# A change to a kernel

A Trainium2 kernel in Tile. Each change is traced through the code before it is run; then its result is given, and at the end why.

## The inputs

From the reference program:

~~~python
D_MODEL = 1024
BATCH = 1
SEQ = 256
DEPTH = 2
GRID_W = 64
CTX_LEN = 256
EPS = 1e-6
ROPE_BASE = 10000.0
N_MOD = 9
N_MOD_CTX_LAST = 5
N_BRANCH = 4
BRANCH_W = 512
FFN_HIDDEN = 2816
MLA_HEADS = 4
MLA_NOPE = 128
MLA_ROPE = 64
MLA_V = 128
MLA_Q_RANK = 256
MLA_KV_RANK = 256
MLA_BLOCK = 128
HY_W = 512
HY_EMB = 33
HY_FILT = 64
HY_SHORT = 3
HY_FAST_PCT = 0.3
HY_SLOW_PCT = 1.5
HY_TARGET = 1e-2
S5_W = 512
S5_H = 16
S5_G = S5_W // S5_H
S5_P = 64
NA_HEADS = 8
NA_DIM = 64
NA_WIN_R = 8
NA_WIN_C = 16
IN_SPLITS = (MLA_KV_RANK, MLA_ROPE, NA_HEADS * NA_DIM, NA_HEADS * NA_DIM, S5_W,
             MLA_Q_RANK, NA_HEADS * NA_DIM, 3 * HY_W, N_BRANCH * D_MODEL)
N_KV_SIDE = 5
N_IN = sum(IN_SPLITS)
N_CTX_COLS = sum(IN_SPLITS[:N_KV_SIDE])
kernel_name = 'hybrid_mla_hyena_s5_natten_block'
~~~

The reference program's inputs, by name, type and shape:

~~~text
x: float32 [1, 256, 1024]
c: float32 [1, 1024]
ctx: float32 [1, 256, 1024]
c_ctx: float32 [1024]
w_mod: float32 [2, 1024, 9216]
b_mod: float32 [2, 9216]
norm_g: float32 [2, 6, 1024]
ffn_w_in: float32 [2, 2, 1024, 5632]
ffn_w_out: float32 [2, 2, 2816, 1024]
w_in: float32 [2, 1024, 8256]
mla_g_q: float32 [2, 256]
mla_g_kv: float32 [2, 256]
mla_w_uq: float32 [2, 256, 4, 192]
mla_w_ukv: float32 [2, 256, 4, 256]
na_rpb: float32 [2, 8, 15, 31]
hy_conv_w: float32 [2, 3, 1536]
hy_conv_b: float32 [2, 1536]
hy_bias: float32 [2, 512]
hy_w1: float32 [2, 33, 64]
hy_b1: float32 [2, 64]
hy_freq1: float32 [2, 64]
hy_w2: float32 [2, 64, 64]
hy_b2: float32 [2, 64]
hy_freq2: float32 [2, 64]
hy_w3: float32 [2, 64, 1024]
s5_lam_re: float32 [2, 2, 32, 64]
s5_lam_im: float32 [2, 2, 32, 64]
s5_log_dt: float32 [2, 2, 32]
s5_b_re: float32 [2, 2, 32, 64, 16]
s5_b_im: float32 [2, 2, 32, 64, 16]
s5_c_re: float32 [2, 2, 32, 16, 64]
s5_c_im: float32 [2, 2, 32, 16, 64]
s5_d: float32 [2, 512]
s5_w_glu: float32 [2, 512, 1024]
s5_b_glu: float32 [2, 1024]
w_branch: float32 [2, 4, 512, 1024]
w_out: float32 [2, 1024, 1024]
~~~

## The kernel

This version passes the check below. Parts that the changes do not touch are left out, as marked.

~~~python
import math
from contextlib import ExitStack
import numpy as np
import concourse.bass as bass
import concourse.tile as tile
from concourse import mybir
from concourse.masks import make_identity
F32 = mybir.dt.float32
F32R = mybir.dt.float32r
BF16 = mybir.dt.bfloat16
AF = mybir.ActivationFunctionType
ALU = mybir.AluOpType
AX = mybir.AxisListType
P = 128
D = 1024
KT = 8
L = 2
NF = 22
NTOK = 512
EPS = 1e-6
EBASE = float(np.float32(np.e))
RMS_D = 32.0
Z_CKV, Z_KR, Z_NK, Z_U, Z_CQ, Z_NQ, Z_HY, Z_GATE = 0, 2, 3, 7, 11, 13, 17, 29
def _rope_swap():
    i = np.arange(64).reshape(2, 2, 16)
    return i[:, ::-1, :].reshape(64)
def _constants():
    f32 = np.float32
# ... lines 29 to 33 left out
    fwd = np.stack([cf, -sf], 0).reshape(2, 2, P, 256).transpose(2, 0, 1, 3)
    inv = np.stack([cf.T, -sf.T], 0).reshape(2, 2, P, 256).transpose(2, 0, 1, 3) / 256.0
# ... lines 36 to 45 left out
    c["decay"] = np.exp(-t01 * deltas).astype(f32).reshape(2, P, 512).transpose(1, 0, 2)
# ... lines 47 to 51 left out
    cos = np.stack([cs, cs], 2).reshape(256, 64).T
    sin = np.stack([-sn, sn], 2).reshape(256, 64).T
# ... lines 54 to 60 left out
    e = np.zeros((4, 32, 16), f32)
    e[:, :16] = np.eye(16)
    c["eye16"] = e.reshape(P, 16)
    return c
NFIN = 6
RAW0 = 16
WPF = 2
OW = 1.0
JB = 8
def layout(i):
    i = {k: np.asarray(v) for k, v in i.items()}
    o = {}
    o["ctx"] = i["ctx"].reshape(2, P, D)
    o["x"] = i["x"].reshape(2, P, D)
# ... lines 75 to 80 stand in the diff
    o["fin"] = i["ffn_w_in"].reshape(L, 2, KT, P, 2, NF, P).transpose(0, 1, 5, 4, 3, 2, 6)
    def outw(w, nk):
        s = w.shape[:-2]
        ns = len(s)
        r = w.reshape(s + (nk, P, 2, 512))
        na = (nk - NFIN) // 2
        a = r[..., : 2 * na, :, :, :].reshape(s + (na, 2, P, 2, 512))
        pre = tuple(range(ns))
        a = a.transpose(pre + (ns + 3, ns, ns + 2, ns + 1, ns + 4))
        b = w.reshape(s + (nk, P, D))[..., nk - NFIN :, :, :]
        return a, b
    o["foa"], o["fob"] = outw(i["ffn_w_out"], NF)
    o["woa"], o["wob"] = outw(i["w_out"], KT)
# ... lines 94 to 100 left out
    o["winf"] = fm.reshape(L, KT, P, 61, P).transpose(0, 3, 2, 1, 4)
    o["winv"] = part(3).reshape(L, 2, 4, P, 2, 256).transpose(0, 4, 1, 3, 2, 5)
    o["gq"] = i["mla_g_q"].reshape(L, 2, P).transpose(0, 2, 1)
    o["gkv"] = i["mla_g_kv"].reshape(L, 2, P).transpose(0, 2, 1)
    uq = i["mla_w_uq"]
    uq = np.concatenate([uq, uq[..., 128 + _rope_swap()]], -1)
    o["wuq"] = uq.reshape(L, 2, P, 2, 2, 256).transpose(0, 3, 2, 1, 4, 5)
    o["wukv"] = i["mla_w_ukv"].reshape(L, 2, P, 2, 2, 256).transpose(0, 3, 2, 1, 4, 5)
# ... lines 109 to 112 left out
    o["rpb"] = i["na_rpb"][:, :, dr, dc].reshape(L, 4, 2, 2, P, 256).transpose(0, 1, 4, 2, 3, 5)
    o["cw"] = i["hy_conv_w"].reshape(L, 3, 12, P).transpose(0, 3, 2, 1)
    o["cb"] = i["hy_conv_b"].reshape(L, 12, P).transpose(0, 2, 1)
    o["hyd"] = i["hy_bias"].reshape(L, 1, 512)
    o["hw1"], o["hw2"], o["hw3"] = i["hy_w1"], i["hy_w2"], i["hy_w3"]
    o["hv"] = np.stack([i["hy_b1"], i["hy_freq1"], i["hy_b2"], i["hy_freq2"]], -1)
    def sp(a):
        return a.reshape(L, 2, 2, 8, 2, 64).transpose(4, 5, 0, 3, 1, 2).reshape(P, 64)
    dt = np.broadcast_to(i["s5_log_dt"][..., None], (L, 2, 32, 64))
    o["s5p"] = np.stack([sp(i["s5_lam_re"]), sp(i["s5_lam_im"]), sp(dt)], 1)
    def bp(a):
        return a.reshape(L, 2, 2, 8, 2, 64, 16).transpose(0, 3, 4, 5, 1, 2, 6)
    def cp(a):
        return a.reshape(L, 2, 2, 8, 2, 16, 64).transpose(0, 3, 4, 6, 1, 2, 5)
    o["s5bc"] = np.stack(
        [bp(i["s5_b_re"]), bp(i["s5_b_im"]), cp(i["s5_c_re"]), cp(i["s5_c_im"])], 4
    ).reshape(L, 8, P, 4, 64)
    d = i["s5_d"].reshape(L, 2, 8, 2, 16)
    d = np.concatenate([d, d], -1)
    o["s5d"] = d.transpose(1, 3, 4, 0, 2).reshape(P, L, 8)
    o["wglu"] = i["s5_w_glu"].reshape(L, 4, P, 2, 4, P).transpose(0, 4, 2, 1, 3, 5)
    o["bglu"] = i["s5_b_glu"].reshape(L, 8, P).transpose(0, 2, 1)
    o["wbr"] = i["w_branch"].reshape(L, 4, 4, P, 4, 256).transpose(0, 1, 4, 3, 2, 5)
    o.update(_constants())
    return {k: np.ascontiguousarray(v) for k, v in o.items()}
def build(tc, A):
    nc = tc.nc
    V, S, G, T = nc.vector, nc.scalar, nc.gpsimd, nc.tensor
    st = ExitStack()
    PS = bass.MemoryType.PSUM
    def pool(stack, name, bufs=1, space=None, side=None):
        if space is None:
            return stack.enter_context(tc.tile_pool(name=name, bufs=bufs, side=side, reuse_waits="tile"))
        return stack.enter_context(tc.tile_pool(name=name, bufs=bufs, space=space))
    def dma(o, i):
        return nc.sync.dma_start(o, i)
    def after(*ins):
        stack = ExitStack()
        for i in ins:
            stack.enter_context(tc.issue_after(i.ins))
        return stack
    with st, tc.manual_schedule(engines={mybir.EngineType.PE}):
        cp = pool(st, "cp")
        hp = pool(st, "hp")
        wp = pool(st, "wp", 3)
        rp = pool(st, "rp", 4)
        sp = pool(st, "sp", 2)
        psa = pool(st, "psa", 4, PS)
        psy = pool(st, "psy", 4, PS)
        dp = pool(st, "dp", 1, bass.MemoryType.DRAM)
        ident = cp.tile([P, P], F32, name="ident")
        make_identity(nc, ident)
        mhalf = cp.tile([P, 4], F32, name="mhalf")
        V.memset(mhalf, -0.5)
        ones = cp.tile([P, 1], F32, name="ones")
# ... lines 168 to 177 left out
        mark = {}
        def wchunk(src, shape, place=None):
            w = rp.tile(shape, F32, tag="raw", name="raw")
            dma(w, src)
            wh = place() if place else wp.tile(shape, F32R, tag="wh", name="wh")
            wl = place() if place else wp.tile(shape, F32R, tag="wl", name="wl")
            mark["wh"] = S.activation(wh, w, AF.Copy)
            mark["wl"] = V.tensor_tensor(wl, w, wh.bitcast(F32), op=ALU.subtract)
            return wh, wl
# ... lines 187 to 192 left out
        def split(hi, lo, src, scale=1.0):
            S.activation(hi, src, AF.Copy, scale=scale)
# ... lines 195 to 198 left out
        def rstd(ss0, ss1, n, w=1):
# ... lines 200 to 205 left out
            mark["pool"] = G.tensor_tensor(r[:, :w], v[:, :w], mhalf[:, :w], op=ALU.pow)
            return r
        md = [cp.tile([P, 2, 72], F32, name=f"md{l}") for l in range(L)]
        ngt = [cp.tile([P, 6, KT], F32, name=f"ng{l}") for l in range(L)]
        bmt = [cp.tile([P, 72], F32, name=f"bm{l}") for l in range(L)]
        for l in range(L):
            dma(ngt[l], A["ng"][l])
            dma(bmt[l], A["bmod"][l])
        def mod_steps(l, js, act, raw=None):
            if callable(act):
                act = act()
            for j in js:
                ss = [1] if l == 1 and j >= 5 else [0, 1]
                for k in range(KT):
                    w = raw() if raw else rp.tile([P, D], F32, tag="raw", name="raw")
# ... lines 221 to 223 left out
                    for s in ss if both else [1]:
# ... lines 225 to 227 left out
                        V.scalar_tensor_tensor(
                            jk, w, 0.5, act[s], op0=ALU.mult, op1=ALU.mult, accum_out=md[l][:, s, c : c + 1]
                        )
                    if not both and (0 in ss or k % 2):
                        s = ss[0]
                        G.tensor_tensor(w, w, act[s], op=ALU.mult)
                        S.activation(w, w, AF.Copy, scale=0.5, accum_out=md[l][:, s, c : c + 1])
                    n = 4 if raw else KT
                    if (k + 1) % n == 0:
                        for s in ss:
                            m = md[l][:, s, c + 1 - n : c + 1]
                            V.tensor_tensor(m, m, bmt[l][:, c + 1 - n : c + 1], op=ALU.add)
                    yield
        def mod_flow(l, js, act, raw=None):
# ... lines 242 to 244 left out
            ws, back = {}, []
            def load(n):
                if n < len(tiles):
                    j, k = tiles[n]
                    ws[n] = raw() if raw else rp.tile([P, D], F32, tag="raw", name="raw")
                    (G.dma_start if raw else dma)(ws[n], A["wmod"][l, j, k])
            def finish():
                while back:
                    back.pop(0)()
            def sums(w, s, c):
                with after(mark["wh"]):
                    S.activation(w, w, AF.Copy, scale=0.5, accum_out=md[l][:, s, c : c + 1])
            def bias(j, ss):
                for s in ss:
                    m = md[l][:, s, j * KT : (j + 1) * KT]
                    V.tensor_tensor(m, m, bmt[l][:, j * KT : (j + 1) * KT], op=ALU.add)
            if raw:
                load(0)
                yield
            for n, (j, k) in enumerate(tiles):
                finish()
                if not raw:
                    load(n)
                c = j * KT + k
                w = ws.pop(n)
                ss = [1] if l == 1 and j >= 5 else [0, 1]
                both = l == 0 and j >= JB
                fast = ss if both else [1]
                slow = [s for s in ss if s not in fast]
                for s in fast:
                    jk = sp.tile([P, D], BF16, tag="sq", name="jk", bufs=1)
                    with after(mark["wl"]):
                        V.scalar_tensor_tensor(
                            jk, w, 0.5, act[s], op0=ALU.mult, op1=ALU.mult, accum_out=md[l][:, s, c : c + 1]
                        )
                for s in slow:
                    G.tensor_tensor(w, w, act[s], op=ALU.mult)
                    back.append(lambda w=w, s=s, c=c: sums(w, s, c))
                if k == KT - 1:
                    back.append(lambda j=j, ss=ss: bias(j, ss))
                if raw:
# ... lines 286 to 291 stand in the diff
        def pre_coeff(l, base, gi, streams):
            a = cp.tile([P, 2, KT], F32, tag="pa", name="pa", bufs=2)
            for s in streams:
                V.scalar_tensor_tensor(
                    a[:, s], md[l][:, s, (base + 1) * KT : (base + 2) * KT], 1.0, ngt[l][:, gi], op0=ALU.add, op1=ALU.mult
                )
                V.tensor_scalar(a[:, s], a[:, s], RMS_D, None, op0=ALU.mult)
            return lambda s, k: (a[:, s, k : k + 1], md[l][:, s, base * KT + k : base * KT + k + 1])
        def gate_rows(l, base, gi, fac, streams):
            gr = cp.tile([P, 2, D], F32, tag="grow", name="grow", bufs=1)
            gc = cp.tile([P, 2, KT], F32, tag="gc", name="gc", bufs=2)
            for s in streams:
                V.scalar_tensor_tensor(
                    gc[:, s], md[l][:, s, (base + 2) * KT : (base + 3) * KT], fac * RMS_D, ngt[l][:, gi], op0=ALU.mult, op1=ALU.mult
                )
            s0, n = streams[0], len(streams)
            ps = psy.tile([P, 512], F32, tag="py", name="psg")
            T.transpose(ps[: n * KT, :P], gc[:, s0:].rearrange("p s k -> p (s k)"), ident)
            gs = sp.tile([P, 512], F32, tag="t", name="gs")[:, :P]
            S.activation(gs[: n * KT], ps[: n * KT, :P], AF.Copy)
            gd = dp.tile([1, 2 * D], F32, tag="gd", name="gd", bufs=2)
            dma(gd[:, : n * D].rearrange("o (k p) -> (o k) p", p=P), gs[: n * KT])
            dma(gr[:, s0:].rearrange("p s d -> p (s d)"), gd[:, : n * D].to_broadcast([P, n * D]))
            return gr
        def new_h():
            hh = hp.tile([P, KT, NTOK], F32R, tag="hh", name="hh")
            hl = hp.tile([P, KT, NTOK], F32R, tag="hl", name="hl")
# ... lines 319 to 322 left out
        def norm_rows(xr, ss):
            r = rstd(ss[:, 0:1], ss[:, 1:2], D)
            xn = [sp.tile([P, 512], F32, tag="xn", name="xn", bufs=4) for _ in range(2)]
            mark["xn"] = V.tensor_scalar(xn[0], xr[:, :512], r[:, :1], None, op0=ALU.mult)
            S.activation(xn[1], xr[:, 512:], AF.Copy, scale=r[:, :1])
            return xn
        def norm_turn(xn, hfs=(0, 1)):
            pts = {}
            for hf in hfs:
                pts[hf] = (psy if hf else psa).tile([P, 512], F32, tag="py" if hf else "pa", name="pt")
# ... lines 333 to 336 left out
        def norm_cols(pts, t, coeff, h, hfs=(0, 1), swap=0):
            s = t // 2
            hh, hl = h
            c = slice(t * P, (t + 1) * P)
            for hf in hfs:
# ... lines 342 to 349 left out
                ks = slice(hf * 4, hf * 4 + 4)
                if hf == swap:
                    V.tensor_copy(hh[:, ks, c], h3)
                else:
                    mark["act"] = S.activation(hh[:, ks, c], h3, AF.Copy)
                mark["dve"] = V.tensor_tensor(hl[:, ks, c], h3, hh[:, ks, c].bitcast(F32), op=ALU.subtract)
        def boundary(m, ys, xr, nxt):
# ... lines 357 to 359 left out
            for d in range(2):
                mark["ssq"] = sumsq(ss, d, ys[d])
                tt.append(sp.tile([P, 512], F32, tag="t", name="tt"))
# ... lines 363 to 365 left out
            for d in range(2):
                dd = slice(d * 512, (d + 1) * 512)
                mark["stt"] = V.scalar_tensor_tensor(xr[:, dd], tt[d], r[:, :1], xr[:, dd], op0=ALU.mult, op1=ALU.add)
# ... lines 369 to 378 left out
            def turn(hfs=(0, 1)):
                if not box:
                    box.append(norm_turn(xn))
                norm_cols(box[0], m, nxt["coeff"], nxt["h"], hfs)
            return turn
        def outproj(lhs, nk, wa, wb, toks, nxt, xpool2, place, step=lambda w: None):
# ... lines 385 to 394 left out
            for d in range(2):
                for m in toks:
                    pl, tg = (psy, "py") if d == 0 else (psa, "pa")
                    ys[m][d] = pl.tile([P, 512], F32, tag=tg, name="y")
                for c in range(na):
                    wh, wl = wchunk(wa[d, c], [P, 2, 512])
                    for j in range(2):
                        for m in toks:
                            om(m, d, 2 * c + j, wh[:, j], wl[:, j])
# ... lines 404 to 406 left out
            for i, m in enumerate(toks):
                xr = (xpool2() if i < 2 else xp).tile([P, D], F32, tag="xr", name="xr", bufs=2)
                dma(xr, nxt["src"][m])
                for d in range(2):
                    dd = slice(d * 512, (d + 1) * 512)
# ... lines 412 to 415 left out
                late.append(boundary(m, ys[m], xr, nxt))
            if nxt["out"] is not None:
                return []
            if len(toks) == 2:
                with after(mark["ssq"], mark["stt"]):
                    late[0]([0])
                with after(mark["xn"]):
# ... lines 423 to 426 left out
        LAT, CTX = slice(256, 512), slice(0, 256)
# ... lines 428 to 435 left out
        def unit(l, i, h, f, ab, cs_all):
            hh, hl = h
            box, done, joint_ = [], {}, [False]
            def run(cs, upto=KT):
                if not box:
                    box.append(wchunk(A["fin"][l, i, f, ab], [P, KT, P]))
                    box.append(None)
# ... lines 443 to 447 left out
                if box[1] is None:
                    box[1] = psa.tile([P, 512], F32, tag="pa", name="pin")
                (wh, wl), ps = box
                mm3(ps[:, c], [(wh[:, k], wl[:, k], hh[:, k, c], hl[:, k, c]) for k in range(k0, upto)], k0 == 0, upto == KT and not (joint and c is LAT))
# ... lines 452 to 455 left out
        def ffn(l, i, h, late, toks, nxt, gp, step, rows, fill, begun=(), xpool2=None):
            g = []
            begun = list(begun)
            cs_all = slice(min(toks) * P, NTOK)
            def new_unit(f, ab):
                return begun.pop(0) if begun else unit(l, i, h, f, ab, cs_all)
            def gate(f, ps):
# ... lines 463 to 468 left out
                g.append((gg[:, 0], gg[:, 1]))
            for f in range(NF):
                u = [new_unit(f, ab) for ab in range(2)]
                if late and f == 0:
                    u2 = [new_unit(1, ab) for ab in range(2)]
                    pss = []
                    def keep(v):
                        def run(cs):
                            ps = v(cs)
                            if cs is CTX:
                                pss.append(ps)
# ... lines 480 to 494 left out
            def lhs(kt, m):
                ms = slice(m * P, (m + 1) * P)
# ... lines 497 to 507 left out
        def act_load():
            a = [xp.tile([P, D], F32, tag="xr", name="act") for _ in range(2)]
            for s in range(2):
                dma(a[s], actd[s].to_broadcast([P, D]))
# ... lines 512 to 516 left out
        def ahead(stack, gp, name, slices):
# ... lines 518 to 521 left out
            gen = s5_tables(E, L - 1, slices, tabd, sds, tq, lambda: psy.tile([P, 512], F32, tag="py", name="pn"))
# ... lines 523 to 533 left out
        def stepper(gens, total, skip=0):
            todo = [g for g, _ in gens]
            rate = sum(c for _, c in gens) / total
            state = {"credit": 0.0, "skip": skip}
            def step(weight):
                if state["skip"]:
                    state["skip"] -= 1
                    return
                state["credit"] += rate * weight
                while todo and state["credit"] > 1e-6:
                    try:
                        next(todo[0])
                        state["credit"] -= 1.0
                    except StopIteration:
                        todo.pop(0)
            return step
        class Gates:
            def __init__(self, stack, name, before=None):
                self.stack, self.name, self.before, self.pools = stack, name, before or {}, []
            def __call__(self, i):
                while len(self.pools) <= i:
                    n = len(self.pools)
                    if n in self.before:
# ... lines 557 to 567 stand in the diff
                V.scalar_tensor_tensor(acf, acg, 1.0, acf, op0=ALU.add, op1=ALU.mult)
                for s in range(2):
                    for hf in range(2):
                        ps = psa.tile([P, 512], F32, tag="pa", name="psr")
                        for j in range(4):
                            T.matmul(
                                ps[:, j * P : (j + 1) * P],
                                lhsT=acf[:, s, hf * 4 + j : hf * 4 + j + 1].to_broadcast([P, P]),
                                rhs=ident,
                                start=True,
                                stop=True,
                            )
                        S.activation(act[s][:, hf * 512 : (hf + 1) * 512], ps, AF.Copy)
                    dma(actd[s], act[s][0:1])
                xs0, xn0, pt0 = {}, {}, {}
                for t in TALL:
                    xs0[t] = tp.tile([P, D], F32, name=f"x0_{t}")
                raw0 = lambda: tp.tile([P, D], F32, tag="raw0", name="raw0", bufs=RAW0)
                ms0 = mod_steps(0, [0], act, raw0)
                pm = [psy.tile([P, 512], F32, tag="py", name="pm1") for _ in range(2)]
                def rows0(t, load=True):
                    if load:
# ... lines 590 to 594 left out
                row = tp.tile([2, D], F32, name="mrow")
                ca = cp.tile([P, 2, KT], F32, tag="pa", name="pa", bufs=2)
                co = lambda s, k: (ca[:, s, k : k + 1], md[0][:, s, k : k + 1])
                h = new_h()
                begun = [unit(0, 0, h, f, ab, slice(0, NTOK)) for f, ab in ((0, 0), (0, 1), (1, 0))]
                late = []
                def ctx_cols(t):
                    norm_cols(norm_turn(xn0[t], [0]), t, co, h, [0])
                    late.append(lambda: norm_cols(norm_turn(xn0[t], [1]), t, co, h, [1], t % 2))
# ... lines 604 to 614 left out
                for hf in range(2):
                    hs = slice(hf * 512, (hf + 1) * 512)
                    kc = slice(KT + hf * 4, KT + hf * 4 + 4)
                    for q in range(4):
                        next(ms0)
                        w = raw0()
                        mark["sp"] = dma(w, A["wm1"][hf, q])
                        for k in range(2):
                            T.matmul(
                                pm[hf][0:2],
                                lhsT=acf[:, :, 2 * q + k],
# ... lines 626 to 637 left out
                    S.activation(row[:, hs], pm[hf][0:2], AF.Copy, scale=0.5)
                    for f in START[4] if hf else ():
                        f()
                    pmt = psy.tile([P, 512], F32, tag="py", name="pmt")
                    for k in range(4):
                        T.transpose(pmt[:, 2 * k : 2 * k + 2], row[:, hs][:, k * P : (k + 1) * P], ident[:2, :2])
                    pmv = pmt[:, :8].rearrange("p (k s) -> p s k", s=2)
                    for s in (1, 0):
                        V.tensor_tensor(md[0][:, s, kc], pmv[:, s], bmt[0][:, kc], op=ALU.add)
                        V.scalar_tensor_tensor(
                            ca[:, s, hf * 4 : hf * 4 + 4], md[0][:, s, kc], 1.0, ngt[0][:, 0, hf * 4 : hf * 4 + 4], op0=ALU.add, op1=ALU.mult
                        )
                        V.tensor_scalar(ca[:, s, hf * 4 : hf * 4 + 4], ca[:, s, hf * 4 : hf * 4 + 4], RMS_D, None, op0=ALU.mult)
                    for t in TLAT:
                        norm_cols(pt0[t], t, co, h, [hf], t % 2)
                for f in START[5]:
# ... lines 654 to 659 stand in the diff
                with tc.high_priority(offset=-300), after(mark["sp"], mark["pool"], mark["dve"]):
                    setup_s5(tc, A, s5d, tp5, dma, cmul)
            gp(1)
            hs = ExitStack()
            hyp = hs.enter_context(tc.tile_pool(name="hym", bufs=1, reuse_waits="tile"))
            def close_hy():
                for _ in hyg:
                    pass
                hs.close()
            gp.before[2] = close_hy
            hyg = hyena_filters(tc, A, hyp, psy, Hd, dma, cp, sp, rp, split)
            def fill0():
                nxt.update(src=xsrc, out=None, keep=TALL, coeff=pre_coeff(0, 3, 2, [0, 1]), h=new_h())
            acts = []
            def acts0():
                if not acts:
# ... lines 676 to 682 stand in the diff
                half[0] += 1
                if half[0] % 2 == 0:
                    with after(mark["sp"], mark["dve"]):
                        next(hyg, None)
            late = ffn(0, 0, h, late, TALL, nxt, gp, step0, lambda: gate_rows(0, 0, 1, 0.5, [0, 1]), fill0, begun)
            h = nxt["h"]
        E = dict(locals())
        for l in range(L):
            last = l == L - 1
            toks = TLAT if last else TALL
            streams = [1] if last else [0, 1]
            nx = dict(src=xd, out=None, keep=toks)
            late = mixer(E, l, h, late, toks, streams, nx)
            h = nx["h"]
            with ExitStack() as fs:
                gp = Gates(fs, f"B{l}")
# ... lines 699 to 701 left out
                else:
# ... lines 703 to 705 left out
                    x1, raw1 = mod_ring(fs, "mrB")
# ... lines 707 to 710 left out
                    st1 = stepper([(mod_flow(0, [8], act1, raw1), 10), (mod_flow(1, [0, 1, 2], act1, raw1), 26)], 48, 4)
                    tg1 = ahead(fs, gp, "s5p", range(0, 3))
# ... lines 713 to 717 left out
            if not last:
                with ExitStack() as fs:
                    gp = Gates(fs, "C")
# ... lines 721 to 723 left out
                    x2, raw2 = mod_ring(fs, "mrC")
                    st2 = stepper([(mod_flow(1, [3, 4, 5, 6, 7, 8], act_load, raw2), 50)], 54, 4)
                    tg2 = ahead(fs, gp, "s5q", range(3, 8))
# ... lines 727 to 736 left out
    V.tensor_scalar(q, q, 0.25, None, op0=ALU.mult)
    V.tensor_tensor(z, q, q, op=ALU.mult)
# ... lines 739 to 741 left out
        V.scalar_tensor_tensor(s, s, k, z, op0=ALU.add, op1=ALU.mult)
    V.scalar_tensor_tensor(s, s, 1.0, q, op0=ALU.add, op1=ALU.mult)
    V.tensor_scalar(c, z, -1.0 / 3628800.0, None, op0=ALU.mult)
    for k in (1.0 / 40320.0, -1.0 / 720.0, 1.0 / 24.0, -0.5):
        V.scalar_tensor_tensor(c, c, k, z, op0=ALU.add, op1=ALU.mult)
    for _ in range(2):
        V.tensor_tensor(z, s, s, op=ALU.mult)
        V.scalar_tensor_tensor(s, c, 1.0, s, op0=ALU.add, op1=ALU.mult)
        V.tensor_scalar(s, s, 2.0, None, op0=ALU.mult)
        V.tensor_scalar(c, z, -2.0, None, op0=ALU.mult)
def reduce2pi(V, n, r, ang):
# ... lines 753 to 755 left out
    c2 = float(np.float32(np.round((two_pi - c1) * 2.0**20) / 2.0**20))
    c3 = float(np.float32(two_pi - c1 - c2))
    V.tensor_scalar(n, ang, float(np.float32(1.0 / two_pi)), magic, op0=ALU.mult, op1=ALU.add)
# ... lines 759 to 762 left out
def hyena_filters(tc, A, hp, psy, Hd, dma, cp, sp, rp, split):
    nc = tc.nc
    V, S, T = nc.vector, nc.scalar, nc.tensor
    zft = hp.tile([33, 256], F32, name="zft")
    dma(zft, A["zft"])
    raw = rp.tile([P, D], F32, tag="raw", name="raw")
    dma(raw, A["dftf"].rearrange("p a b k -> p (a b k)"))
    dft = cp.tile([P, 2, D], F32R, tag="grow", name="dft0", bufs=1)
    split(dft[:, 0], dft[:, 1], raw)
    dft = dft.rearrange("p w (a b k) -> p w a b k", a=2, b=2)
    dec = hp.tile([P, 2, 512], F32, name="dec0")
    dma(dec, A["decay"])
    for l in range(L):
        hv = hp.tile([64, 4], F32, tag="hv", name="hv")
        dma(hv, A["hv"][l])
        w1 = hp.tile([33, 64], F32, tag="w1", name="w1")
        dma(w1, A["hw1"][l])
        w2 = hp.tile([64, 64], F32, tag="w2", name="w2")
        dma(w2, A["hw2"][l])
        raw = rp.tile([P, D], F32, tag="raw", name="raw")
        dma(raw[0:64], A["hw3"][l])
        w3 = hp.tile([P, D], F32R, tag="w3", name="w3")
        w3l = hp.tile([P, D], F32R, tag="w3l", name="w3l")
        nc.gpsimd.memset(w3l[64:128].bitcast(F32), 0.0)
        for r in (slice(0, 64), slice(64, 128)):
            S.activation(w3[r], raw[0:64], AF.Copy)
        V.tensor_tensor(w3l[0:64], raw[0:64], w3[0:64].bitcast(F32), op=ALU.subtract)
        hyd = hp.tile([1, 512], F32, tag="hyd", name="hyd")
# ... lines 791 to 794 left out
        for i, w in enumerate((w1, w2)):
            ps = psy.tile([P, 512], F32, tag="py", name="psm")
            T.matmul(ps[:64, :256], lhsT=w, rhs=cur, start=True, stop=True)
            a = hp.tile([64, 256], F32, tag="a", name="a")
            n = hp.tile([64, 256], F32, tag="n", name="n")
# ... lines 800 to 804 left out
            cur = hp.tile([64, 256], F32, tag="cur", name="cur")
# ... lines 806 to 808 left out
        c2 = hp.tile([P, 256], F32R, tag="c2", name="c2")
        S.activation(c2[0:64], cur, AF.Copy)
        V.tensor_tensor(c2[64:128], cur, c2[0:64].bitcast(F32), op=ALU.subtract)
        fsd = []
        for nt in range(2):
            f12 = []
            for j in range(2):
                ps = psy.tile([P, 512], F32, tag="py", name="psm")
                c = slice(nt * P, (nt + 1) * P)
                js = slice(j * 512, (j + 1) * 512)
                T.matmul(ps, lhsT=c2[:, c], rhs=w3[:, js], start=True, stop=False)
                T.matmul(ps, lhsT=c2[:, c], rhs=w3l[:, js], start=False, stop=True)
                f = hp.tile([P, 512], F32, tag="f12", name="f12", bufs=2)
                V.tensor_tensor(f, ps, dec[:, nt], op=ALU.mult)
# ... lines 823 to 829 stand in the diff
                hi = hp.tile([P, 512], F32R, tag="sh", name="sh", bufs=4)
                lw = sp.tile([P, 512], F32R, tag="xn", name="sl", bufs=4)
                split(hi, lw, su)
                pair.append((hi, lw))
            fsd.append(pair)
            yield
        yield
        for ri in range(2):
            for kt in range(2):
                ps = psy.tile([P, 512], F32, tag="py", name="psm")
                for nt in range(2):
                    c = slice(kt * P, (kt + 1) * P)
                    for i, (a, b) in enumerate(((0, 0), (0, 1), (1, 0))):
# ... lines 843 to 849 left out
                H = hp.tile([P, 512], F32, tag="f12", name="H", bufs=2)
                S.activation(H, ps, AF.Copy)
# ... lines 852 to 861 left out
def setup_s5(tc, A, s5d, tp, dma, cmul):
    nc = tc.nc
    V, S, G = nc.vector, nc.scalar, nc.gpsimd
    C = L * 32
    tab = tp.tile([P, C, S5_TAB], F32, name="s5tab")
    t5 = s5_views(tab)
    kr, ki, r8 = (t5[k] for k in ("kr", "ki", "r8"))
    pw = [tp.tile([P, C, 9], F32, name=f"s5pw{i}") for i in range(2)]
    tl = lambda n: tp.tile([P, C], F32, name="s5s_" + n)
    prm = tp.tile([P, 3, C], F32, name="s5s_prm")
# ... lines 872 to 879 left out
    V.tensor_tensor(a, re, dt, op=ALU.mult)
    V.tensor_tensor(b, im, dt, op=ALU.mult)
# ... lines 882 to 884 left out
    sincos(V, tp, "s5", [P, C], b, sn, cm)
    lr, li, l1 = (tl(n) for n in ("lr", "li", "l1"))
    V.tensor_tensor(li, er, sn, op=ALU.mult)
    V.tensor_tensor(l1, er, cm, op=ALU.mult)
    V.tensor_tensor(lr, l1, er, op=ALU.add)
    V.tensor_scalar(t, er, -1.0, None, op0=ALU.add)
    V.tensor_tensor(l1, l1, t, op=ALU.add)
    den = tl("den")
    V.tensor_tensor(den, re, re, op=ALU.mult)
    V.tensor_tensor(t, im, im, op=ALU.mult)
    V.tensor_tensor(den, den, t, op=ALU.add)
    V.reciprocal(den, den)
    V.tensor_tensor(t, l1, re, op=ALU.mult)
    V.tensor_tensor(u, li, im, op=ALU.mult)
    V.tensor_tensor(t, t, u, op=ALU.add)
    V.tensor_tensor(kr, t, den, op=ALU.mult)
    V.tensor_tensor(t, li, re, op=ALU.mult)
    V.tensor_tensor(u, l1, im, op=ALU.mult)
    V.tensor_tensor(t, t, u, op=ALU.subtract)
    V.tensor_tensor(ki, t, den, op=ALU.mult)
    V.tensor_tensor(r8, er, er, op=ALU.mult)
    V.tensor_tensor(r8, r8, r8, op=ALU.mult)
    V.tensor_tensor(r8, r8, r8, op=ALU.mult)
    def powers(tr, ti, zr, zi, n):
# ... lines 909 to 912 left out
        tmp = tp.tile([P, C, 4], F32, tag="s5pt", name="s5pt")
        cr, ci = zr, zi
        for w in (2, 4, 8):
            nr = tp.tile([P, C], F32, tag="s5nr", name="s5nr", bufs=2)
            ni = tp.tile([P, C], F32, tag="s5ni", name="s5ni", bufs=2)
            cmul(G, nr, ni, cr, ci, cr, ci, tmp[:, :, 0])
            cr, ci = nr, ni
            if w < 8:
                bc = lambda x: x.unsqueeze(2).to_broadcast([P, C, w])
# ... lines 922 to 944 left out
    V.tensor_scalar(one_s, cm, 1.0, None, op0=ALU.add)
    cr, ci = one_s, sn
    for _ in range(3):
        nr = tp.tile([P, C], F32, tag="s5nr", name="s5nr", bufs=2)
        ni = tp.tile([P, C], F32, tag="s5ni", name="s5ni", bufs=2)
# ... lines 950 to 979 left out
def s5_tables(E, l, slices, tabd, sds, tp, py):
    A, cmul, ident = E["A"], E["cmul"], E["ident"]
    nc = E["tc"].nc
    V, S, G, T = nc.vector, nc.scalar, nc.gpsimd, nc.tensor
    dma = G.dma_start
    d5 = tp.tile([P, L, 8], F32, name="d5t")
    dma(d5, A["s5d"])
    eye = tp.tile([P, 16], F32, name="eyet")
    dma(eye, A["eye16"])
    bk = lambda t, n: t.unsqueeze(3).to_broadcast([P, 4, n, 16])
    bh = lambda t, n: t.unsqueeze(2).to_broadcast([P, 4, n, 16])
    b8 = lambda t: t.unsqueeze(3).to_broadcast([P, 4, 8, 8])
    b1 = lambda t: t.unsqueeze(2).to_broadcast([P, 4, 8, 8])
    scratch = lambda: E["sp"].tile([P, 512], F32, tag="t", name="t4")
    sync = nc.sync.dma_start
    def first(sl):
        s5t = tp.tile([P, 4, S5_TAB], F32, tag="s5t", name="s5t")
        sync(s5t, E["s5d"][l][:, sl * 4 : sl * 4 + 4])
        prm = tp.tile([P, 5, 4, 16], F32, tag="prm", name="prm")
# ... lines 999 to 1002 left out
    def toeplitz(sl):
        tz = tp.tile([P, 4, P], F32, tag="tz", name="tz")
# ... lines 1005 to 1012 left out
    for i, sl in enumerate(slices):
        late[0]()
        rin = tp.tile([P, S5_IN], F32, tag="rin", name="rin")
        vvt = tp.tile([P, 1152], F32, tag="vvt", name="vvt")
# ... lines 1017 to 1019 left out
        tmp = tp.tile([P, 4, 9, 16], F32, tag="tmp", name="tmp")
        bbt = tp.tile([P, 144], F32, tag="bb", name="bb")
        G.memset(bbt[:, 128:144], 0.0)
        bb = bbt[:, 0:128].rearrange("p (r x h) -> p r x h", r=2, x=4)
        h16 = lambda t: t.unsqueeze(2).to_broadcast([P, 4, 16])
# ... lines 1025 to 1033 left out
        for d in range(2):
            S.activation(
                dec[:, d], s5["r8"][:, 2 * d : 2 * d + 2].unsqueeze(1).unsqueeze(3).to_broadcast([P, 2, 2, 64]), AF.Copy
# ... lines 1037 to 1044 left out
        wt = tp.tile([P, 2, 4, 8, 16], F32, tag="wt", name="wt")
        wr, wi, br_, bi = bk(s5["wr"], 8), bk(s5["wi"], 8), bh(bb[:, 0], 8), bh(bb[:, 1], 8)
        for part in range(2):
# ... lines 1048 to 1051 left out
            with E["after"](E["mark"]["wl"]):
# ... lines 1053 to 1057 left out
        for ri in range(2):
            ps = py()
            for x in range(4):
                T.transpose(ps[:, x * P : (x + 1) * P], wt[:, ri, x], ident)
            S.activation(o["W"][:, ri], ps, AF.Copy)
        S.dma_start(tabd[0][:, sl], rin)
        pk = py()
        for d in range(2):
            for ri in range(2):
                for q in range(4):
                    e, g2 = q // 2, q % 2
                    rows = slice(g2 * 64, g2 * 64 + 64)
# ... lines 1070 to 1077 left out
        strip = tp.tile([P, 240], F32, tag="strip", name="strip")
        S.activation(strip[:, 0:128], pk[:, 128:256], AF.Copy)
        S.activation(strip[:, 128:240], pk[:, 16:128], AF.Copy)
# ... lines 1081 to 1085 left out
        late = [
            lambda sl=sl, strip=strip: strips(sl, strip),
            lambda sl=sl, box=box: box.append(toeplitz(sl)),
# ... lines 1089 to 1099 left out
        self.gen, self.at, self.cond, self.done = gen, 0.0, None, False
# ... lines 1101 to 1107 left out
        while not all(x.done for x in lanes):
# ... lines 1109 to 1119 left out
def mixer(E, l, h, late, toks, streams, nx):
    tc, A = E["tc"], E["A"]
    nc = tc.nc
    V, S, G, T = nc.vector, nc.scalar, nc.gpsimd, nc.tensor
    pool, dma = E["pool"], E["dma"]
    cp, sp, dp, psa, psy = E["cp"], E["sp"], E["dp"], E["psa"], E["psy"]
# ... lines 1126 to 1129 left out
    NA = slice(lo, NTOK)
    FULL = slice(0, NTOK)
# ... lines 1132 to 1134 left out
    def pa():
        return psa.tile([P, 512], F32, tag="pa", name="pm")
    def py():
        return psy.tile([P, 512], F32, tag="py", name="pn")
    def zunit(ti, full=False):
        box = []
        def run(cs=None):
            if not box:
                box.append(wchunk(A["winf"][l, ti], [P, KT, P]))
                box.append(pa())
# ... lines 1145 to 1159 left out
    def zfine(ti, cs):
        W = wchunk(A["winf"][l, ti], [P, KT, P])
        ps = pa()
# ... lines 1163 to 1165 left out
    with ms:
# ... lines 1167 to 1175 left out
        def gates_early(n):
            for j in range(KT):
# ... lines 1178 to 1180 left out
                early.append(tg)
                yield UNIT / 4 * nf, 0
        def merge(n, br, post=lambda j: None):
            for jp in range(4):
                tgs = []
                for jj in range(2):
                    if early and n == 2:
                        tgs.append(early[jp * 2 + jj])
# ... lines 1189 to 1192 left out
                    tgs.append(tg[:, NA])
                    yield UNIT / 4 * nf, 0
                wb = wchunk(A["wbr"][l, n, jp], [P, 4, 256])
                for jj in range(2):
                    j, tg = jp * 2 + jj, tgs[jj]
                    pp = pa()
                    js = slice(jj * P, (jj + 1) * P)
# ... lines 1200 to 1215 left out
        def fill_lane():
            udv = ud.rearrange("(s h) g c -> g h s c", h=16)
            for q in range(4):
                ps = yield from zfine(Z_U + q, FULL)
                u = sp.tile([P, 8, 64], F32, tag="t", name="u")
                S.activation(u, ps.rearrange("p (c s) -> p s c", s=8), AF.Copy)
# ... lines 1222 to 1235 left out
        def softmax(ps, nk, pool_, tag, bufs=2):
# ... lines 1237 to 1245 left out
        def turned(pr, nk, pool_):
            pt = py()
# ... lines 1248 to 1250 left out
            S.activation(ptS[:, :nk], pt[:, :nk], AF.Copy)
            return ptS
        with ExitStack() as as_:
# ... lines 1254 to 1265 left out
            def roped(ps, cs, scale):
                o = sp.tile([P, NTOK], F32, tag="t", name="ro")
                if cs.start == 0:
                    S.activation(o[0:64, 0:256], ps[0:64, 0:256], AF.Copy, scale=scale)
# ... lines 1270 to 1274 left out
            def stacked(o, hq, src, cs, scale=1.0):
                a, b = (slice(0, 64), slice(64, 128))[:: -1 if hq else 1]
                S.activation(o[a, cs], src, AF.Copy, scale=scale)
                V.scalar_tensor_tensor(o[b, cs], src, scale, o[a, cs].bitcast(F32), op0=ALU.mult, op1=ALU.subtract)
            def squares(pss, cs):
                ck, sqs = [], []
                for ps in pss:
                    c = ap.tile([P, NTOK], F32, tag="pts", name="ck", bufs=2)
                    S.activation(c[:, cs], ps[:, cs], AF.Copy)
                    q = sp.tile([P, NTOK], F32, tag="h3", name="t")
                    S.activation(q[:, cs], ps[:, cs], AF.Square)
                    ck.append(c)
                    sqs.append(q)
                return ck, sqs
            def sums(sqs, t0):
                pss = py()
# ... lines 1291 to 1294 left out
                S.activation(sv[:, t0:4], pss[:, t0:4], AF.Copy)
                return rstd(sv[:, t0:4], None, 256, 4 - t0)
            def normed(ck, r, t0, gvec):
                cs = slice(t0 * P, NTOK)
                prb = py()
                for t in range(t0, 4):
                    T.matmul(
                        prb[:, t * P : (t + 1) * P],
                        lhsT=r[:, t - t0 : t - t0 + 1].to_broadcast([P, P]),
# ... lines 1304 to 1308 left out
                for i in range(2):
# ... lines 1310 to 1312 left out
                    res.append((hi, lw))
                return res
            gt = E["cp"].tile([P, 2, D], F32R, tag="grow", name="grow", bufs=1).rearrange("p a (b c) -> p (a b) c", b=2)
            krd, krl, qs = gt[:, 0], gt[:, 1], gt[:, 2:4]
            first = []
            def keep(v):
                def run(cs):
                    ps = v(cs)
                    if cs is E["CTX"]:
                        first.append(ps)
                        if len(first) == 2:
                            first.extend(squares(first, FULL))
                        if len(first) == 5:
                            kr = roped(ps, FULL, 1.0)
                            for o in (slice(0, 64), slice(64, 128)):
                                S.activation(krd[o], kr, AF.Copy)
# ... lines 1329 to 1331 left out
            def mla():
# ... lines 1333 to 1345 left out
                for hp_ in range(2):
# ... lines 1347 to 1349 left out
                    for hq in range(2):
                        ps = pa()
                        mm3(ps, [(wkv[0][:, k, hq, 0:128], wkv[1][:, k, hq, 0:128], ckvn[k][0], ckvn[k][1]) for k in range(2)])
                        kn.append([ap.tile([P, NTOK], F32R, tag="kn", name="kn", bufs=4) for _ in range(2)])
                        split(*kn[hq], ps)
                        yield UNIT / 4, 0
                    for hq in range(2):
                        for part in range(2):
# ... lines 1358 to 1363 left out
                            if part == 0:
                                qn.append([sp.tile([P, NTOK], F32R, tag="xn", name="qn", bufs=4) for _ in range(2)])
# ... lines 1366 to 1532 left out
        with ExitStack() as hs:
            yp = pool(hs, f"yp{l}")
            dfts = []
            for name in ("dftf", "dfti"):
                raw = E["rp"].tile([P, D], F32, tag="raw", name="raw")
# ... lines 1538 to 1563 left out
            sT = [
                yp.tile([P, 4, 512], F32R, name="sT"),
                E["cp"].tile([P, 2, D], F32R, tag="grow", name="sTl", bufs=1).rearrange("p a (b c) -> p (a b) c", b=2),
            ]
            x0 = []
            def hy_in():
                t0 = lo // P
                def turn(i, v):
                    ps = py()
                    for t in sorted(toks):
                        T.transpose(ps[:, t * P : (t + 1) * P], v[:, t * P : (t + 1) * P], ident)
                    c = slice(i * P, (i + 1) * P)
                    split(sT[0][:, t0:4, c], sT[1][:, t0:4, c], ps[:, NA].rearrange("p (t c) -> p t c", c=P))
# ... lines 1577 to 1677 left out
    tc, A, dp, dma, cmul = E["tc"], E["A"], E["dp"], E["dma"], E["cmul"]
    sp, ident, wchunk, mm3, split = E["sp"], E["ident"], E["wchunk"], E["mm3"], E["split"]
    nc = tc.nc
    V, S, G, T = nc.vector, nc.scalar, nc.gpsimd, nc.tensor
# ... lines 1682 to 1693 left out
    V.tensor_scalar(bgh, bgh, 0.5, None, op0=ALU.mult)
# ... lines 1695 to 1795 left out
        at = lambda ri, x: (x // 2) * 256 + ri * 128 + (x % 2) * 64
# ... lines 1797 to 1813 left out
        V.tensor_tensor(xq, xq, tv, op=ALU.add)
# ... lines 1815 to 1978 left out
    A = {}
    for name, a in arrays.items():
        A[name] = nc.dram_tensor(name, a.shape, mybir.dt.from_np(a.dtype), kind="ExternalInput").ap()
# ... lines 1982 to 1986 left out
~~~

## The check

Each version is built for the chip and then run in the instruction-level simulator with its race detector on. The run must end, and the outputs must be finite and agree with the reference within bounds. A version can fail by a data race, a semaphore race, a deadlock, NaN or inf, wrong values, a read of memory that it has not written, or a refusal by the build. The simulator fills memory that was never written with NaN and refuses most reads of bytes that still belong to an earlier tile. Tile gives a tile its slot at its first write; tiles of one tag take their slots in the order in which the code first writes them, while other ready work may be reordered; a deadlock over slots is found when the kernel is built. The race detector takes semaphore waits and drains, with what follows from them, as order. Queue order serves between TensorE's matmuls and transposes, except in the row-tile case below; on another engine it does not order a compute instruction's write after an earlier compute instruction's read, whatever the distance. It also counts as data races, when nothing orders them, two engines on one PSUM bank and 32-partition quadrant, reads included; two matmuls from different row tiles of one tiling mode into one bank and quadrant; and two Pool instructions in which different Q7 cores both read or both write the same 16 partitions, the cores being counted from each operand's start partition. A wait on an engine's compute instruction covers its earlier compute instructions. Most reads of SBUF or PSUM bytes last written under another tensor's name are refused, padding included.

## Change 1, to the kernel above

~~~diff
--- before.py
+++ after.py
@@ -75,6 +75,12 @@
     o["cc"] = np.stack([i["c_ctx"], i["c"][0]])
     o["wmod"] = i["w_mod"].reshape(L, D, 9, KT, P).transpose(0, 2, 3, 4, 1)
     o["wm1"] = i["w_mod"][0, :, D : 2 * D].reshape(4, 2, P, 2, 512).transpose(3, 0, 2, 1, 4).reshape(2, 4, P, D)
+    o["wmn"] = i["w_mod"][0, :, 5 * D : 8 * D].reshape(KT, P, 3, D).transpose(2, 0, 1, 3)
+    sel = np.zeros((P, 8), np.float32)
+    for q in range(4):
+        for s in range(2):
+            sel[32 * q + s, q * 2 + s] = 0.5
+    o["sel"] = sel
     o["ccf"] = o["cc"].reshape(2, KT, P).transpose(2, 0, 1)
     o["bmod"] = i["b_mod"].reshape(L, 72, P).transpose(0, 2, 1)
     o["ng"] = i["norm_g"].reshape(L, 6, KT, P).transpose(0, 3, 1, 2)
@@ -286,6 +292,54 @@
                     load(n + 1)
                 yield
             finish()
+        def mod_pe(tp):
+            sel = tp.tile([P, 8], F32, name="sel")
+            dma(sel, A["sel"])
+            acw = tp.tile([P, KT, 16, 2], F32, name="acw")
+            S.activation(acw, acf.rearrange("p s k -> p k s").unsqueeze(2).to_broadcast([P, KT, 16, 2]), AF.Copy)
+            acw = acw.rearrange("p k i s -> p k (i s)")
+            ws = {}
+            def load(n):
+                if n < 3 * KT:
+                    ws[n] = rp.tile([P, D], F32, tag="raw", name="raw")
+                    dma(ws[n], A["wmn"][n // KT, n % KT])
+            def turn(j, row):
+                pmt = psy.tile([P, 512], F32, tag="py", name="pmt")
+                for b in range(2):
+                    T.matmul(pmt[:, 8 * b : 8 * b + 8], lhsT=row[:, b * P : (b + 1) * P], rhs=sel, start=True, stop=True)
+                jc = slice((5 + j) * KT, (6 + j) * KT)
+                for s in range(2):
+                    V.tensor_tensor(
+                        md[0][:, s, jc].rearrange("p (c b) -> p c b", b=2),
+                        pmt[:, 0:16].rearrange("p (b c s) -> p s c b", b=2, s=2)[:, s],
+                        bmt[0][:, jc].rearrange("p (c b) -> p c b", b=2),
+                        op=ALU.add,
+                    )
+            load(0)
+            yield
+            back = []
+            for n in range(3 * KT):
+                j, k = n // KT, n % KT
+                load(n + 1)
+                w = ws.pop(n)
+                if k == 0:
+                    if back:
+                        turn(*back.pop())
+                    row = tp.tile([P, 256], F32, tag="mrow", name="mrow")
+                ps = psy.tile([P, 512], F32, tag="py", name="psm")[:, :256]
+                for c in range(4):
+                    T.matmul(
+                        ps[32 * c : 32 * c + 32], lhsT=acw[:, k], rhs=w[:, c * 256 : (c + 1) * 256], start=True, stop=True
+                    )
+                with after(mark["wl"]):
+                    if k == 0:
+                        V.tensor_copy(row, ps)
+                    else:
+                        V.tensor_tensor(row, row, ps, op=ALU.add)
+                if k == KT - 1:
+                    back.append((j, row))
+                yield
+            turn(*back.pop())
         def mod_ring(stack, name):
             q = pool(stack, name)
             return lambda: q, lambda: q.tile([P, D], F32, tag="xr", name="mraw", bufs=2)
@@ -557,11 +611,11 @@
                         self.before[n]()
                     self.pools.append(pool(self.stack, f"gp{self.name}{n}"))
                 return self.pools[i]
+        acf = cp.tile([P, 2, KT], F32, name="acf")
         with ExitStack() as fs:
             with ExitStack() as s0:
                 tp = pool(s0, "start")
                 act = [tp.tile([P, D], F32, name=f"act{s}") for s in range(2)]
-                acf = tp.tile([P, 2, KT], F32, name="acf")
                 dma(acf, A["ccf"])
                 acg = tp.tile([P, 2, KT], F32, name="acg")
                 S.activation(acg, acf, AF.Tanh, scale=0.5)
@@ -654,6 +708,7 @@
                     f()
             nxt = {}
             gp = Gates(fs, "A")
+            mq = pool(fs, "mq")
             gp(0)
             with ExitStack() as s1:
                 tp5 = pool(s1, "s5s")
@@ -676,7 +731,7 @@
                     with after(mark["sp"]):
                         acts.extend(act_load())
                 return acts
-            st0 = stepper([(mod_flow(0, [2, 3, 4, 5, 6, 7], acts0), 49)], 50, 10)
+            st0 = stepper([(mod_flow(0, [2, 3, 4], acts0), 25), (mod_pe(mq), 26)], 46, 10)
             half = [0]
             def step0(w):
                 st0(w)
@@ -823,7 +878,7 @@
                 f12.append(f)
             pair = []
             for op in (ALU.add, ALU.subtract):
-                su = hp.tile([P, 512], F32, tag="su", name="su", bufs=1)
+                su = sp.tile([P, 512], F32, tag="t", name="su")
                 V.tensor_tensor(su, f12[0], f12[1], op=op)
                 if nt == 0 and op == ALU.add:
                     V.tensor_tensor(su[0:1], su[0:1], hyd, op=ALU.add)
~~~

### Trace

1. The hunks in order.
 - `layout`: new arrays `wmn` [3, 8, 128, 1024] and `sel` [128, 8].
 - `mod_pe(tp)`: new generator. It uses tiles `sel`, `acw` and `mrow` from its pool, `raw` from `rp` (4 slots), and `psm`/`pmt` from `psy` tag `py` (4 banks). It writes `md[0]` for j = 5, 6, 7.
 - `acf` moves from `start` to `cp`.
 - A new pool `mq` opens in `fs`.
 - `st0` becomes `mod_flow` over [2, 3, 4] followed by `mod_pe`, with total 46 in place of 50 and skip 10.
 - Hyena `su` moves from `hp` to `sp` tag `t`.

2. Layout of `wmn`. The reshape `(KT, P, 3, D)` with transpose `(2, 0, 1, 3)` makes `A["wmn"][j, k]` a [128, 1024] block of input rows k*128+p and columns (5+j)*1024 onward. `bmod` and `wmod` use j*1024 + k*128 + p. `ccf` is [p, s, k], so `acw[:, k]` holds the coefficient of the same input row, repeated as column 2i+s. Contraction over partitions is right.

3. Selection. `ps[32c + 2i + s, n]` is the sum for stream s at output column c*256+n. All 128 rows are written by four M=32 matmuls, so `row` is wholly written before use. In `turn`, `pmt[p, 8b + 2q + s]` = 0.5*row[32q+s, b*128+p]. The rearrangement `p (b c s) -> p s c b` sends this to index 2c+b, which is column block c*256+b*128. That matches `(c b)` in `md`. The 0.5 also fits: `acf` is (tanh+1)*c, twice the silu. Values agree.

4. PE legality. Do the four matmuls collide in one bank? They write quadrants 0 to 3 at starts 0, 32, 64 and 96, all with K=128, so there is one row span and four column tiles. The Trainium skill's PSUM page says different column tiles may use disjoint partitions of a bank at once, while row tiles may not. Each has `start=True` and `stop=True`, and the zero region is only the written quadrant, so no partial sum is lost. In `turn` both matmuls finish their own group; the second clears bits, not data. VectorE takes one PSUM input in each new instruction and reads fp32. Legal.

5. `acf` lifetime. `acw` is written when `mod_pe` first runs, after `s0` closes. `acf` now lives in `cp` and was written by DMA and then by `scalar_tensor_tensor` under the same name. Closed by `acf = cp.tile(...)` ahead of both stacks.

6. `su` in `sp` tag `t`, two slots of 2 KiB: written by `tensor_tensor`, patched in row 0, and read by `split`. Each use ends before the generator yields, so no slot stays held. The move takes 2 KiB from `hym`. `mq` adds 1024 + 1024 + 32 bytes plus padding, and `cp` 64 bytes. Growth is small.

7. Does the stepper drain both generators? In the old code the final `finish()` (the last sums and the bias of j=7) needs more than 48 credits at rate 49/50, so the weight W after the skip exceeds 48.98. The new code gives 51/46 = 1.109 credits per unit of weight. `mod_flow` uses 24 and `mod_pe` 25, with its last `turn` run when credit passes 49, at W of about 44.2. So it finishes. j = 2, 3, 4 finish earlier than before, so `gate_rows(0, 0, 1, ...)` and `pre_coeff(0, 3, 2, ...)` see no later writes.

8. Where do these steps fall? `ffn` has NF = 22 values of f with two units each, 44 units. At one step of weight 1 per unit, less skip 10, that gives only 34, short of the 49 that step 7 demands. `outproj` has its own parameter `step=lambda w: None`. Its chunk loop runs 2*na times, na = (22 - 6)/2 = 8, so 16 chunks. 34 + 16 = 50, exactly the old total. The calls themselves are in omitted lines, but the parameter and the count point to one step per `outproj` chunk.

9. Follow credits on that count. After 34 steps the credit is 34*1.109 = 37.7, so 38 `next` calls have been made: 24 by `mod_flow` and about 14 by `mod_pe`. Some 11 trips of `mod_pe` remain, all during `outproj`. The first chunk of d=0 brings credit to 38.8 and runs another trip.

10. Which banks are held there? `outproj` for TALL (four tokens) has `pl, tg = (psy, "py") if d == 0 else (psa, "pa")` and `ys[m][d] = pl.tile([P, 512], F32, tag=tg, name="y")`. For d=0 the first `om(m, 0, 0, ...)` of each token takes a `py` slot: four tokens, four slots, `psy` has 4. They stay held past the chunk loop, because the `b` weights are added per token in the following `for i, m in enumerate(toks)` loop and `boundary(m, ys[m], xr, nxt)` reads them. In d=1 the four `psa` slots fill as well, so all eight banks belong to `ys`.

11. Now the new step inside that loop: `ps = psy.tile([P, 512], F32, tag="py", name="psm")[:, :256]` followed by four `T.matmul`. It needs a fifth `py` slot. The scope is `tc.manual_schedule(engines={mybir.EngineType.PE})`, so TensorE issues in code order: the `psm` matmul stands before the remaining `om` matmuls. Those must run before `boundary` can release a `py` tile. The `psm` matmul waits for a slot; the slot waits for matmuls behind it on the same queue. Could other ready work get round it? No: the release depends on TensorE itself.

12. Does the old work in these steps have the same need? `mod_flow` uses `rp`, `sp`, VectorE, Pool and ScalarE, and it holds no PSUM. Hyena does use `psy`, but `close_hy` drains it at `gp.before[2]`; its few yields, one per two steps, can end before `outproj`. So PSUM use this late in the ffn is new with `mod_pe`.

13. Other order questions, briefly. `rp`: `load(n + 1)` holds at most two of four raw slots while `wchunk` tiles turn over through ScalarE and VectorE. `after(mark["wl"])` points to an earlier VectorE instruction, so it makes no cycle. The `mrow` slot is reused after `turn(*back.pop())`, which is issued before the next `row` write.

14. Weighing. Values, legality, lifetimes and space close. The slot cycle of steps 9 to 11 holds on every schedule if the hidden lines step inside the `outproj` chunk loop, which the weight count supports strongly. It would be met when the kernel is built, before any simulated instruction. The forecast is a deadlock over the `py` slots; the doubt is only in the unseen step calls.

Verdict before the run: it deadlocks (chance of passing: 17 in 100).

### Result

The version deadlocked.

~~~text
DeadlockException: Deadlock detected!
Tile psm_2873 (needed by I-2874, InstMatmult from kernel.py::331) is waiting for a slot of tag 'py' of pool 'psy' (bufs=4); all of that tag's slots are held by y_2837, y_2838, y_2839, y_2840.
Tile raw_2955 (needed by I-2956, InstDMACopy from kernel.py::154) is waiting for a slot of tag 'raw' (without tag= or offset=, a tile's tag is its name) of pool 'rp' (bufs=4); all of that tag's slots are held by raw_2822, raw_2871, raw_2909, raw_2947.
If the tiles on a line above must be live at the same time, raise bufs= for their tag or give some of them another tag.
  line 2038, in kernel: with tile.TileContext(nc, schedule_with_timeline_sim=True) as tc:
~~~

## Trying a fix

Steps 10 and 11 found it: y_2837 to y_2840 are the four `py` slots of `outproj`'s first half, psm_2873 the fifth request; raw_2955 waits behind that jam. The stepper total 46 in `st0` spreads `mod_pe` too far; its work must end before `outproj`.

~~~diff
--- before.py
+++ after.py
@@ -732,5 +732,5 @@
                         acts.extend(act_load())
                 return acts
-            st0 = stepper([(mod_flow(0, [2, 3, 4], acts0), 25), (mod_pe(mq), 26)], 46, 10)
+            st0 = stepper([(mod_flow(0, [2, 3, 4], acts0), 25), (mod_pe(mq), 26)], 26, 10)
             half = [0]
             def step0(w):
~~~

At 51/26 credits per step, the final `turn` needs credit above 49, reached at step 25 after the skip; the units likely give 34, so nine spare steps precede `outproj`. No `psm` should then meet the `y` tiles. About two trips now share a step, with at most two `raw` slots held by `mod_pe`. Remaining doubts are the hidden step calls, and SBUF space or a race that the deadlock hid. Chance of passing: 77 in 100.

The patched version passed the check.

The run confirms that the slot cycle is gone; the patched version was not run on a chip. The patch cures the fault, giving up the spread of this work into `outproj`. The 34 steps guess at left-out calls. "must end before `outproj`" is too strong: `psa` tiles, ending before d = 1, would likely do. "at most two `raw` slots" is false as a bound: a slot frees only after the matmuls that read it, and later loads take free slots without waiting for those.

## Why change 1 failed

The deciding rule, from code and message: a tile gets its slot at its first write, and here the holders' release lies behind that write on one ordered queue, fixed by `tc.manual_schedule(engines={mybir.EngineType.PE})`. Before the change the deferred `mod_flow` work asked for no PSUM, so its steps could fall inside `outproj` safely.

On a chip. The build stops while the instructions are being ordered, so no program exists and nothing reaches a chip.

The trace in hindsight. The forecast was right, and by the real cause: steps 10 and 11 decided it. Step 13 is false where it says `load(n + 1)` "holds at most two of four raw slots": each `raw` of `mod_pe` is released only after TensorE matmuls, which are stuck, while later loads go on. The message shows all four held; `raw_2871`, just before `psm_2873`, and the two at spacing 38, `raw_2909` and `raw_2947`, are likely such loads, so likely at least three. Steps 8 and 9 rested on left-out step calls; the failing run settles that a `psm` falls while the four `y` tiles are held. The patched version's pass does not settle the exact count of steps.

To carry over. When deferred work spread by a stepper gains tiles of a shared tag, count the steps to find which phase it still runs in, and check whether that phase already holds every slot of the tag, with their release behind the new tile's first write on an engine kept in code order.
